# A change to a kernel

A Trainium2 kernel in raw Bass. Each change is traced through the code before it is run; then its result is given, and at the end why.

## The inputs

From the reference program:

~~~python
D_MODEL = 1024
BATCH = 1
SEQ = 2048
DEPTH = 1
DEC_BATCH = 8
DEC_SEQ = 16
PAST_LEN = 1024
CHUNK = 64
HG_HEADS = 4
HG_DK = 128
HG_DV = 128
HG_WIDTH = HG_HEADS * HG_DV
RW_HEADS = 8
RW_HEAD = 64
RW_WIDTH = RW_HEADS * RW_HEAD
MIX_WIDTH = HG_WIDTH + RW_WIDTH
HG_PROJ = 2 * HG_HEADS * HG_DK + 2 * HG_WIDTH
RW_PROJ = 3 * RW_WIDTH
IN_WIDTH = HG_PROJ + RW_PROJ
RW_DECAY_LORA = 64
RW_ICLR_LORA = 64
RW_VRES_LORA = 32
RW_GATE_LORA = 128
N_GROUPS = 4
EXPERTS_PER_GROUP = 8
N_EXPERTS = N_GROUPS * EXPERTS_PER_GROUP
TOP_K = 2
D_EXPERT = 512
MOE_BLOCK = 128
NORM_EPS = 1e-6
RW_GN_EPS = 64e-5
kernel_name = 'hybrid_hgrn2_rwkv7_hmoe_stream_step'
~~~

The reference program's inputs, by name, type and shape:

~~~text
x_prompt: float32 [1, 2048, 1024]
x_sample: float32 [8, 16, 1024]
state_hgrn: float32 [1, 8, 4, 128, 128]
state_rwkv: float32 [1, 8, 8, 64, 64]
state_shift: float32 [1, 8, 1024]
c_prompt: float32 [1, 1024]
c_sample: float32 [8, 1024]
w_ada: float32 [1, 1024, 6144]
b_ada: float32 [1, 6144]
norm_mix_w: float32 [1, 1024]
norm_ffn_w: float32 [1, 1024]
w_in: float32 [1, 1024, 3584]
w_out: float32 [1, 1024, 1024]
hg_lb_logits: float32 [1, 512]
hg_norm_w: float32 [1, 512]
rw_mu_proj: float32 [1, 1536]
rw_mu_lora: float32 [1, 3, 1024]
rw_w0: float32 [1, 512]
rw_w1: float32 [1, 1024, 64]
rw_w2: float32 [1, 64, 512]
rw_a0: float32 [1, 512]
rw_a1: float32 [1, 1024, 64]
rw_a2: float32 [1, 64, 512]
rw_g1: float32 [1, 1024, 128]
rw_g2: float32 [1, 128, 512]
rw_mu_vres: float32 [0, 1024]
rw_v0: float32 [0, 512]
rw_v1: float32 [0, 1024, 32]
rw_v2: float32 [0, 32, 512]
rw_kk: float32 [1, 512]
rw_ka: float32 [1, 512]
rw_rk: float32 [1, 8, 64]
rw_ln_w: float32 [1, 512]
rw_ln_b: float32 [1, 512]
router_g_w: float32 [1, 1024, 4]
router_g_b: float32 [1, 4]
router_e_w: float32 [1, 4, 1024, 8]
router_e_b: float32 [1, 4, 8]
w_gate: float32 [1, 32, 1024, 512]
w_up: float32 [1, 32, 1024, 512]
w_down: float32 [1, 32, 512, 1024]
final_norm_w: float32 [1024]
~~~

## The kernel

This version passes the check below. Parts that the changes do not touch are left out, as marked.

~~~python
# ... lines 1 to 3 stand in the diff
from concourse import mybir
from concourse.bass import ds
F32 = mybir.dt.float32
I32 = mybir.dt.int32
U32 = mybir.dt.uint32
ALU = mybir.AluOpType
ACT = mybir.ActivationFunctionType
AX = mybir.AxisListType
D = 1024
KD = D // 128
SEQ = 2048
NSEQ, DEC = 8, 16
T = SEQ + NSEQ * DEC
NT = T // 128
# ... lines 18 to 35 left out
N_RK, N_HK = 5, 10
# ... lines 37 to 47 left out
    return np.concatenate([x.astype(np.float32) for x in out + levels + levels_t], axis=1)
# ... lines 49 to 76 left out
def load_hk(eng, t, f, out, landed, parts=((0, N_HK),)):
# ... lines 78 to 81 left out
def project(nc, t, bonus, ends, normed, held, early):
    names = []
    with ExitStack() as ctx:
        def sb(name, shape, dt=F32):
            return ctx.enter_context(nc.sbuf_tensor("pj_" + name, shape, dt))
        sems = {}
        def ev(name):
            if name not in sems:
                sems[name] = sem_of(nc, names, "pj_" + name)
            return sems[name]
# ... lines 92 to 108 left out
        ident = held["ident"]
# ... lines 110 to 120 left out
        carry = sb("carry", [128, 3])
        stat = sb("stat", [128, 2, 4])
        one = sb("one", [128, 1])
        spare = rk[:, :, :].rearrange("p a b -> p (a b)").rearrange("p (a n) -> p a n", n=D)
# ... lines 125 to 201 left out
        def _(eng):
            eng.dma_start(ident[:, :], t["const"][:, 128 * C_ID:128 * C_ID + 128]).then_inc(ev("small_in"), 16)
# ... lines 204 to 271 left out
            for n, c, g in pairs():
# ... lines 273 to 275 left out
                rows = slice(N_RK * 128 * c, N_RK * 128 * (c + 1))
# ... lines 277 to 279 left out
                for s0, s1, ws in ((0, N_LEVELS, w), (N_LEVELS, N_HK, w)) if g < NG - 1 else ((0, low, w), (low, N_LEVELS, LAST), (N_LEVELS, N_HK, w)):
                    rows = slice((N_HK * c + s0) * 128, (N_HK * c + s1) * 128)
# ... lines 282 to 300 left out
        def _(eng):
# ... lines 302 to 411 left out
            for n, c, g in pairs():
# ... lines 413 to 423 left out
                if m is not None:
                    eng.wait_ge(ev("wt_in"), 32)
                    rows = hT_cols(m)
# ... lines 427 to 454 left out
        def _(eng):
# ... lines 456 to 527 left out
            for n, c, g in pairs():
                w, k0 = width(g), token(g)
                def scaled(out, bank, mu, name):
# ... lines 531 to 591 left out
        def _(eng):
            count = 0
            vstep = ev("vector_step")
            def step(ins):
                nonlocal count
                count += 1
                ins.then_inc(vstep, 1)
# ... lines 599 to 632 left out
            def keep_h(m):
# ... lines 634 to 639 left out
                for a in range(2):
                    dst = hT_cols(m)[:, 4 * a:4 * a + 4, :].rearrange("p k (s t) -> p k s t", s=NSEQ)
                    scale, shift = [mod_T[:, :, 32 * (2 * kind + a) + 1:32 * (2 * kind + a) + 9].unsqueeze(3).to_broadcast([128, 4, NSEQ, DEC]) for kind in (1, 0)]
# ... lines 643 to 691 left out
            def keep_bonus(n, c, g):
                eng.wait_ge(ev("bonus_made"), n + 1)
                for odd in range(2):
                    tiles = [ck // 2 for ck in chunks(g) if ck % 2 == odd]
                    q0, q1 = tiles[0] - chunks(g)[0] // 2, tiles[-1] + 1 - chunks(g)[0] // 2
                    rows = slice(64 * odd, 64 * odd + 64)
# ... lines 698 to 799 left out
def recur(nc, t, bonus, ends, normed, held, held_in, early):
    names = []
    names.extend(early.values())
    with ExitStack() as ctx:
        def sb(name, shape, dt=F32):
            return ctx.enter_context(nc.sbuf_tensor("re_" + name, shape, dt))
        sems = {}
        def ev(name):
            if name not in sems:
                sems[name] = sem_of(nc, names, "re_" + name)
            return sems[name]
# ... lines 811 to 814 left out
        rows = sb("rows", [128, 2, 512])
        ident = held["ident"][:, :]
# ... lines 817 to 951 left out
        def _(eng):
# ... lines 953 to 1028 left out
            def product(f, kind, banks, h, c):
                p, o = f % 2, 128 * (h // 2)
                rows = across(c) if kind == RK_B0 else chunk(c)
# ... lines 1032 to 1196 left out
            def quarter(g):
# ... lines 1198 to 1272 left out
            for pair in range(2):
                eng.wait_ge(ev("std_values"), 2)
                for n in range(2):
                    for h in range(8):
                        o = slice(256 * n + 64 * (h // 2), 256 * n + 64 * (h // 2) + 64)
                        for g in (2 * pair, 2 * pair + 1):
                            rows = quarter(g ^ 2)
# ... lines 1280 to 1288 left out
        def _(eng):
# ... lines 1290 to 1301 left out
            def keep_tok(f, n):
# ... lines 1303 to 1305 left out
                for c in range(2):
                    rows = across(c) if n == 1 else chunk(c)
# ... lines 1308 to 1387 left out
            eng.activation(rst[:, 2, :], rst[:, 2, :], ACT.Exp, scale=-0.5).then_inc(ev("y_root"), 1)
# ... lines 1389 to 1395 left out
        def _(eng):
            def finish_y(b):
                p = b % 2
                eng.wait_ge(ev("y_root"), b + 1)
                eng.tensor_tensor(heads(yc[:, :], 8), heads(yc[:, :], 8), rst[:, 2, :].unsqueeze(2).to_broadcast([128, 8, RW_N]), ALU.mult).then_inc(ev("y_step"), 1)
                eng.wait_ge(ev("y_step"), 3 * b + 1)
                eng.tensor_tensor(yc[:, :], yc[:, :], rows[:, 0, :], ALU.mult).then_inc(ev("y_step"), 1)
# ... lines 1403 to 1422 left out
            for n in range(2):
                cols = even[:, n, :]
                eng.tensor_tensor(qbd[n][:, :, :], qbb[p][:, :, :], cols.unsqueeze(1).to_broadcast([128, 4, 128]), ALU.mult).then_inc(ev("back_masked"), 1)
                eng.tensor_tensor(ard[n][:, :, :, :], rkf[TAIL % 3][:, :, RK_A0:RK_A1 + 1, :],
                                  cols.unsqueeze(1).unsqueeze(1).to_broadcast([128, 4, 2, 128]), ALU.mult).then_inc(ev("back_masked"), 1)
# ... lines 1428 to 1434 left out
        def _(eng):
            count = 0
            vstep = ev("vector_step")
            def step(ins):
                nonlocal count
                count += 1
                ins.then_inc(vstep, 1)
# ... lines 1442 to 1448 left out
            eng.sem_inc(ev("zeroed"), 1)
# ... lines 1450 to 1475 left out
            def mask_products(f, n):
# ... lines 1477 to 1481 left out
                for c in range(2):
                    rows = (across(c), chunk(c))[n // 2]
# ... lines 1484 to 1491 left out
            def mask_y(f, lv):
                eng.wait_ge(ev("y_made"), before(f, 5) + lv)
                for g in range(2):
                    src = P_C[:, 256 * g:256 * g + 256] if lv == 1 else (P_C, P_D)[g][:, 0:256]
                    eng.copy_predicated(every_other(Y[lv - 1], g), level_mask(C_LEVEL_T, lv).bitcast(U32).unsqueeze(1).to_broadcast([128, 4, CH]),
                                        heads(src, 4)).then_inc(ev("y_kept"), 1)
            def mask_score(f, n):
                eng.wait_ge(ev("score_made"), before(f, 7) + n + 1)
                src, out = heads(P_ST[:, 256:512], 4), att[f % 2][:, :, :]
                if n == 0:
                    eng.tensor_tensor(out, src, eye[:, :].unsqueeze(1).to_broadcast([128, 4, CH]), ALU.mult).then_inc(ev("scored"), 1)
                else:
                    eng.wait_ge(ev("scored"), before(f, 7) + n)
                    eng.copy_predicated(out, level_mask(C_LEVEL, n - 1).bitcast(U32).unsqueeze(1).to_broadcast([128, 4, CH]), src).then_inc(ev("scored"), 1)
            def keep_xtf(f):
                eng.wait_ge(ev("xtf_made"), f + 1)
                for g in range(2):
                    eng.tensor_tensor(every_other(XTF[f % 2], g), heads((P_A, P_B)[g][:, 256:512], 4),
                                      eye[:, :].unsqueeze(1).to_broadcast([128, 4, CH]), ALU.subtract).then_inc(ev("xtf_kept"), 1)
# ... lines 1511 to 1515 left out
            def o_scale(b):
# ... lines 1517 to 1520 left out
                eng.tensor_tensor(heads(mix[p][:, 0:512], 4), heads(P_O[:, :], 4), hst[:, 1, :].unsqueeze(2).to_broadcast([128, 4, 128]), ALU.mult).then_inc(ev("o_scaled"), 1)
# ... lines 1522 to 1525 left out
            def y_centre(b):
# ... lines 1527 to 1535 left out
                eng.tensor_tensor(by_parity(yc[:, :]), y8, mean.unsqueeze(3).to_broadcast([128, 2, 4, RW_N]), ALU.subtract).then_inc(ev("y_centred"), 1)
# ... lines 1537 to 1541 left out
            def y_bonus(b):
# ... lines 1543 to 1550 left out
                eng.tensor_tensor(vb[:, :], vb[:, :], rows[:, 1, :], ALU.add).then_inc(ev("bonus_ready"), 1)
# ... lines 1552 to 1631 left out
N_GROUPS, PER_GROUP = 4, 8
N_EXPERTS = N_GROUPS * PER_GROUP
TOP_K = 2
NR = N_GROUPS + N_EXPERTS
N_SMALL = 4 + N_GROUPS
D_EXPERT = 512
BLOCK = 32
# ... lines 1639 to 1645 stand in the diff
    for n in matrices:
        src = t[("w_gate", "w_up", "w_down")[n]][0, ds(e, 1)].rearrange("e (p k) n -> p (e k) n", p=128)
        eng.dma_start(gate_up[:, n, :, :] if n < 2 else down[:, :, :], src).then_inc(loaded[n], 16)
def merge(nc, t, expert, gates, wgu, wd, loaded, held, held_in, tables):
    names = []
    with ExitStack() as ctx:
        def sb(name, shape, dt=F32):
            return ctx.enter_context(nc.sbuf_tensor("merge_" + name, shape, dt))
        sems = {}
        def ev(name):
            if name not in sems:
                sems[name] = sem_of(nc, names, "merge_" + name)
            return sems[name]
        wr, wr_bias, ident, iota = [held[name] for name in ("wr", "wr_bias", "ident", "iota")]
        names.append(held_in)
        w = sb("w", [128, KD, D])
        maps = sb("maps", [128, 2, 3, D])
# ... lines 1663 to 1665 left out
        x1 = sb("x1", [128, 2, D])
        h2 = sb("h2", [128, 2, D])
# ... lines 1668 to 1675 left out
        pick = sb("pick", [128, N_GROUPS, PER_GROUP])
        es = sb("es", [128, PER_GROUP])
        ex = sb("ex", [128, 8])
        zeros = sb("zeros", [128, D])
# ... lines 1680 to 1685 left out
        def tiles(eng, body):
# ... lines 1687 to 1694 left out
        def _(eng):
            def at_tile(i, n):
                return n * 128 if i is None else i * 256 + n * 128
            def load_m(i, n):
                if n >= 2:
                    eng.wait_ge(ev("m_turned"), at(i, 2, n - 1))
                eng.dma_start(m_in[:, n % 2, :], t["mix"][ds(at_tile(i, n), 128), :]).then_inc(ev(f"m_in{n % 2}"), 16)
            def load_x(i, n):
                if i is None and n == NT - 1:
                    src = t["x_sample"].rearrange("b t d -> (b t) d")
                else:
                    src = t["x_prompt"][0, ds(at_tile(i, n), 128), :]
                eng.dma_start(x[:, n % 2, :], src).then_inc(ev(f"x_in{n % 2}"), 16)
            def body(i, n):
                p = n % 2
                eng.wait_ge(ev("x1_ready"), at(i, 2, n + 1))
                eng.dma_start(t["x1"][ds(at_tile(i, n), 128), :], x1[:, p, :]).then_inc(ev(f"x1_out{p}"), 16)
                if not (i is None and n + 3 > NT - 1):
                    load_m(i, n + 3)
# ... lines 1714 to 1724 stand in the diff
                            eng.dma_start(maps[DEC * s:DEC * s + DEC, 1, a, :],
                                          t["mods"][1 + s:2 + s, row * D:row * D + D].to_broadcast([DEC, D])).then_inc(ev("sample_maps_in"), 16)
                if i is None:
                    for e, matrix in {0: [(0, 0)], 1: [(0, 1)], NT - 3: [(0, 2), (1, 0)], NT - 2: [(1, 1)], NT - 1: [(1, 2)]}.get(n, []):
                        load_expert(eng, t, e, wgu[e], wd[e], loaded[e], [matrix])
            load_m(None, 0)
            load_m(None, 1)
            for half in range(2):
                for part in range(2):
                    k, c = slice(4 * part, 4 * part + 4), slice(512 * half, 512 * half + 512)
                    eng.dma_start(w[:, k, c], t["w_out"][0].rearrange("(k p) n -> p k n", p=128)[:, k, c]).then_inc(ev(f"w_in{half}{part}"), 16)
            load_x(None, 0)
            for n, row in enumerate((GATE1, SCALE2, SHIFT2)):
                eng.dma_start(maps[:, 0, n, :], t["mods"][0:1, row * D:row * D + D].to_broadcast([128, D])).then_inc(ev("maps_in"), 16)
            load_x(None, 1)
            load_m(None, 2)
            for n, c in enumerate((C_ID, C_CUM, C_ONES)):
                eng.dma_start(tables["const"][:, n, :], t["const"][:, 128 * c:128 * c + 128]).then_inc(ev("tables_in"), 16)
            eng.dma_start(tables["iota"][:, :], t["iota"]).then_inc(ev("tables_in"), 16)
# ... lines 1744 to 1750 stand in the diff
        @block.tensor
        def _(eng):
            def turn_m(i, n):
# ... lines 1754 to 1756 left out
                for k in range(KD):
                    ins = eng.transpose(PT0[:, k, :], m_in[:, n % 2, 128 * k:128 * k + 128], ident[:, :])
# ... lines 1759 to 1777 left out
            def logits(i, n):
# ... lines 1779 to 1783 left out
                for k in range(KD):
                    for c in range(2):
                        tokens = slice(64 * c, 64 * c + 64)
# ... lines 1787 to 1802 left out
        def _(eng):
# ... lines 1804 to 1819 left out
            def body(i, n):
# ... lines 1821 to 1825 left out
                if n >= 2:
                    eng.wait_ge(ev(f"h2_out{n % 2}"), at(i, 16, 16 * (n // 2)))
                    eng.wait_ge(ev("h2_turned"), at(i, 2, n - 1))
                eng.activation(h2[:, n % 2, :], x1[:, n % 2, :], ACT.Square, accum_out=stat[:, 0:1]).then_inc(ev("squared"), 1)
# ... lines 1830 to 1832 left out
                eng.activation(stat[:, 3:4], stat[:, 2:3], ACT.Exp, scale=-0.5).then_inc(ev("root_ready"), 1)
# ... lines 1834 to 1842 left out
        def _(eng):
            count = 0
            vstep = ev("vector_step")
            def step(ins):
                nonlocal count
                count += 1
                ins.then_inc(vstep, 1)
# ... lines 1850 to 1856 left out
            def norm(i, n):
# ... lines 1858 to 1865 left out
                eng.tensor_tensor(x1[:, p, :], PO[:, :, :].rearrange("p a b -> p (a b)"), m[:, 0, :], ALU.mult).then_inc(ev("out_read"), 1)
                eng.wait_ge(ev("out_read"), at(i, 2, n + 1))
                eng.wait_ge(ev(f"x_in{p}"), at(i, 16, 16 * (n // 2 + 1)))
                eng.tensor_tensor(x1[:, p, :], x1[:, p, :], x[:, p, :], ALU.add).then_inc(ev("x1_ready"), 1)
                eng.wait_ge(ev("squared"), at(i, 2, n + 1))
                eng.tensor_scalar(stat[:, 1:2], stat[:, 0:1], 1.0 / D, NORM_EPS, ALU.mult, ALU.add).then_inc(ev("var_ready"), 1)
# ... lines 1872 to 1874 left out
                eng.tensor_tensor(h2[:, p, :], h2[:, p, :], m[:, 2, :], ALU.add).then_inc(ev("h2_ready"), 1)
# ... lines 1876 to 1924 left out
            eng.memset(zeros[:, :], 0.0).then_inc(ev("zeros_made"), 1)
# ... lines 1926 to 1930 left out
def experts(nc, t, expert, gates, wgu, wd, loaded, tables):
    names = []
    with ExitStack() as ctx:
        def sb(name, shape, dt=F32):
            return ctx.enter_context(nc.sbuf_tensor("moe_" + name, shape, dt))
        sems = {}
        def ev(name):
            if name not in sems:
                sems[name] = sem_of(nc, names, "moe_" + name)
            return sems[name]
        NA = NT * TOP_K
        names += loaded[0] + loaded[1]
        KE = D_EXPERT // 128
# ... lines 1944 to 1953 stand in the diff
        blocks_f = sb("blocks_f", [128, 2, N_EXPERTS])
        first_f = sb("first_f", [128, N_EXPERTS])
# ... lines 1956 to 1971 stand in the diff
        sg = sb("sg", [128, 128])
        hid = sb("hid", [128, 128])
        hT = sb("hT", [128, KE, BLOCK])
        y = [sb(f"y{p}", [128, 256]) for p in range(2)]
        PTY = ctx.enter_context(nc.psum_tensor("moe_PTY", [128, 2, 512], F32))
        PG = ctx.enter_context(nc.psum_tensor("moe_PG", [128, 2, 512], F32))
        PH = ctx.enter_context(nc.psum_tensor("moe_PH", [128, 2, 512], F32))
# ... lines 1979 to 1990 stand in the diff
        PLACE_GROUPS = ((0, 9), (9, 17), (17, 26), (26, NA))
        def total(eng):
            return eng.value_load(table[0:1, N_EXPERTS // 2:N_EXPERTS // 2 + 1], min_val=MIN_BLOCKS * N_EXPERTS, max_val=MAX_BLOCKS)
        def blocks_of_pair(eng, i):
            packed = eng.value_load(table[0:1, ds(i, 1)], min_val=0, max_val=PACK * PACK * (MAX_BLOCKS + 1) - 1)
            return packed // (PACK * PACK), packed // PACK % PACK, packed % PACK
        with nc.Block() as block:
            @block.sync
            def _(eng):
                def load_pair(i):
                    before, first, second = blocks_of_pair(eng, i - 1)
                    for p in range(2):
                        done = before + first if p == 0 else before + first + second
                        eng.wait_ge(ev("gu_made"), done)
                        load_expert(eng, t, i * 2 + p, wgu[p], wd[p], loaded[p], range(2))
# ... lines 2006 to 2025 stand in the diff
                    eng.dma_start(dst, out[n % 3]).then_inc(ev(f"out{n % 3}"), 16)
                for p in range(3):
                    eng.wait_ge(ev(f"out{p}"), 16 * len(range(p, NT, 3)))
            @block.vector
            def _(eng):
                count = 0
                vstep = ev("vector_step")
                def step(ins):
                    nonlocal count
                    count += 1
                    ins.then_inc(vstep, 1)
                    eng.wait_ge(vstep, count)
# ... lines 2038 to 2043 left out
                eng.sem_inc(ev("member_ready"), 1)
# ... lines 2045 to 2071 left out
                eng.sem_inc(ev("table_ready"), 1)
# ... lines 2073 to 2079 left out
                step(eng.tensor_copy(dest[:, :, :], dest_f[:, :, :]))
                flat = dest[:, :, :].rearrange("p a b -> p (a b)")
                step(eng.tensor_scalar(block_i[:, :], flat, 5, None, ALU.logical_shift_right))
                step(eng.tensor_copy(block_f[:, :], block_i[:, :]))
                step(eng.scalar_tensor_tensor(place[:, :], block_f[:, :], -float(BLOCK), dest_f[:, :, :].rearrange("p a b -> p (a b)"),
                                              ALU.mult, ALU.add))
                for a0, a1 in PLACE_GROUPS:
                    a, n_a = slice(a0, a1), a1 - a0
# ... lines 2088 to 2112 stand in the diff
                eng.wait_ge(ev("gathered0"), 16)
                turn_x(0)
                n_pairs = total(eng) // 2
                with eng.Fori(0, n_pairs) as i:
                    for p in range(2):
                        g = i * 2 + p
                        eng.wait_ge(ev(f"gathered{1 - p}"), i * 16 + (16 + 16 * p))
                        eng.wait_ge(ev("gu_made"), g + 1)
                        turn_x(1 - p)
# ... lines 2122 to 2132 stand in the diff
                        eng.wait_ge(ev(f"out{n % 3}"), 16 * (n // 3))
# ... lines 2134 to 2143 stand in the diff
                    if n >= 2:
                        normalise(n - 2)
                normalise(NT - 2)
                normalise(NT - 1)
            @block.scalar
# ... lines 2149 to 2159 stand in the diff
                    for p in range(2):
# ... lines 2161 to 2181 stand in the diff
                        eng.wait_ge(ev("final_ready"), n - 2)
                    eng.activation(squares, sums[n % 3], ACT.Square, accum_out=m[:, 0:1]).then_inc(ev("final_squared"), 1)
                    eng.wait_ge(ev("final_squared"), n + 1)
                    eng.activation(m[:, 1:2], m[:, 0:1], ACT.Ln, scale=1.0 / D, bias=eps[:, :]).then_inc(ev("final_log"), 1)
                    eng.wait_ge(ev("final_log"), n + 1)
                    eng.activation(m[:, 2:3], m[:, 1:2], ACT.Exp, scale=-0.5).then_inc(ev("final_root"), 1)
            @block.gpsimd
            def _(eng):
                eng.memset(eps[:, :], NORM_EPS).then_inc(ev("eps_ready"), 1)
                eng.wait_ge(ev("table_ready"), 1)
                n_blocks = total(eng)
                eng.wait_ge(ev("rows_ready"), 1)
# ... lines 2194 to 2229 stand in the diff
                by_expert = member[:, :, :].rearrange("p n e -> p e n")
                for h, experts_of in enumerate((slice(0, CUT), slice(CUT, N_EXPERTS))):
# ... lines 2232 to 2238 stand in the diff
                        ins = eng.matmul(PH[32 * q:32 * q + 32, 0, 0:MAX_BLOCKS + 1], is_place[:, n, :], is_block[:, n, :], start=(n < 4), stop=(n >= NA - 4))
# ... lines 2240 to 2245 stand in the diff
                    eng.wait_ge(ev("hid_ready"), g + 1)
                    for k in range(KD):
                        for q in range(4):
                            ins = eng.matmul(PG[32 * q:32 * q + 32, 0, 0:256].rearrange("p (a b) -> p a b", a=2), xT[:, k, :], wgu[p][:, :, k, 128 * q:128 * q + 128],
                                             start=(k == 0), stop=(k == KD - 1))
                    ins.then_inc(ev("gu_made"), 1)
                def down(g, p):
                    eng.wait_ge(ev("hT_made"), g)
                    eng.wait_ge(ev("y_kept"), g + 1)
# ... lines 2255 to 2258 left out
                    ins.then_inc(ev("y_made"), 1)
# ... lines 2260 to 2265 left out
                def next_expert(g, i, p):
                    for matrix in range(2):
                        eng.wait_ge(loaded[p][matrix], i * 16 + 16)
                    eng.sem_inc(ev("expert_begun"), 1)
# ... lines 2270 to 2272 left out
                    eng.sem_inc(ev("down_begun"), 1)
# ... lines 2274 to 2280 left out
                with eng.Fori(1, N_EXPERTS // 2) as i:
                    before, first, second = blocks_of_pair(eng, i)
                    next_expert(before, i, 0)
                    rest_of_expert(before, first, 0)
                    next_expert(before + first, i, 1)
# ... lines 2286 to 2305 stand in the diff
    holding = ExitStack()
    shapes = {"wr": [KD, NR], "wr_bias": [NR], "ident": [128], "iota": [N_EXPERTS]}
    held = {name: holding.enter_context(nc.sbuf_tensor(f"held_{name}", [128] + shape, F32, side="right")) for name, shape in shapes.items()}
    held_in = nc.alloc_semaphore("held_in")
    early = {name: nc.alloc_semaphore(f"early_{name}") for name in ("rk0", "rk1", "hk0")}
    with nc.sbuf_tensor("bonus", [128, NT, 8], F32) as bonus, nc.sbuf_tensor("ends", [128, 2, 4, N_ENDS], F32) as ends, \
            nc.sbuf_tensor("normed", [128, KD, 1 + T], F32) as normed:
        project(nc, t, bonus, ends, normed, held, early)
        recur(nc, t, bonus, ends, normed, held, held_in, early)
    with nc.sbuf_tensor("expert", [128, NT, TOP_K], F32) as expert, nc.sbuf_tensor("gates", [128, NT, TOP_K], F32) as gates:
        with ExitStack() as ctx:
            wgu = [ctx.enter_context(nc.sbuf_tensor(f"wgu{p}", [128, 2, KD, D_EXPERT], F32)) for p in range(2)]
            wd = [ctx.enter_context(nc.sbuf_tensor(f"wd{p}", [128, D_EXPERT // 128, D], F32)) for p in range(2)]
# ... lines 2319 to 2321 left out
            merge(nc, t, expert, gates, wgu, wd, loaded, held, held_in, tables)
            holding.close()
            experts(nc, t, expert, gates, wgu, wd, loaded, tables)
SCRATCH = {
    "mods": ((1 + NSEQ, ADA), F32),
    "rk": ((4 * N_RK * 128, T), F32),
    "hk": ((4 * N_HK * 128, T), F32),
# ... lines 2329 to 2336 stand in the diff
    ("new_hgrn_p", (1, 1, HG_HEADS, 128, 128)), ("new_rwkv_p", (1, 1, RW_HEADS, RW_N, RW_N)), ("shift_p", (1, 1, D)),
    ("new_hgrn_s", (1, NSEQ, HG_HEADS, 128, 128)), ("new_rwkv_s", (1, NSEQ, RW_HEADS, RW_N, RW_N)), ("shift_s", (1, NSEQ, D)),
]
# ... lines 2340 to 2345 left out
def shape_constants():
    tok = np.arange(128)[:, None] + 128 * np.arange(NT)[None, :]
    return {
        "const": constants(),
        "reset": resets(),
# ... lines 2351 to 2357 stand in the diff
    from concourse.bass_utils import run_bass_kernel_spmd
    nc = bacc.Bacc("TRN2", target_bir_lowering=False, num_devices=1)
    arrays, t = {}, {}
    given = {name: np.ascontiguousarray(inputs[name]) for name in INPUTS}
# ... lines 2362 to 2365 left out
    for name, (shape, dt) in SCRATCH.items():
        t[name] = nc.dram_tensor(f"scratch_{name}", shape, dt, kind="Internal").ap()
    for name, shape in OUTPUTS:
# ... lines 2369 to 2372 left out
~~~

## The check

Each version is built for the chip and then run in the instruction-level simulator with its race detector on. The run must end, and the outputs must be finite and agree with the reference within bounds. A version can fail by a data race, a semaphore race, a deadlock, NaN or inf, wrong values, a read of memory that it has not written, or a refusal by the build. The simulator fills memory that was never written with NaN and refuses most reads of bytes that still belong to an earlier tile.

## Change 1, to the kernel above

~~~diff
--- before.py
+++ after.py
@@ -1,3 +1,4 @@
+import math
 from contextlib import ExitStack
 import numpy as np
 import concourse.bass as bass
@@ -1639,7 +1640,6 @@
 MIN_BLOCKS = 2
 MAX_BLOCKS = T * TOP_K // BLOCK + MIN_BLOCKS * N_EXPERTS
 N_IOTA = 256
-N_KEPT = 12
 PACK = 128
 LOWEST = -3.0e38
 def load_expert(eng, t, e, gate_up, down, loaded, matrices=range(3)):
@@ -1714,11 +1714,12 @@
                 if not (i is None and n + 2 > NT - 1):
                     load_x(i, n + 2)
                 eng.wait_ge(ev("h2_ready"), at(i, 2, n + 1))
-                eng.dma_start(t["h2"][ds(at_tile(i, n), 128), :], h2[:, p, :]).then_inc(ev(f"h2_out{p}"), 16)
+                eng.dma_start(t["h2"][ds(at_tile(i, n) + BLOCK, 128), :], h2[:, p, :]).then_inc(ev(f"h2_out{p}"), 16)
                 if i is None and n == 0:
                     eng.wait_ge(ev("zeros_made"), 1)
-                for part in range(3):
-                    eng.dma_start(t["y_rows"][ds(at_tile(i, n) * 3 + 128 * part, 128), :], zeros[:, :]).then_inc(ev("zeros_out"), 16)
+                    for name in ("h2", "acc"):
+                        eng.dma_start(t[name][0:BLOCK, :], zeros[0:BLOCK, :]).then_inc(ev("zeros_out"), 16)
+                eng.dma_start(t["acc"][ds(at_tile(i, n) + BLOCK, 128), :], zeros[:, :]).then_inc(ev("zeros_out"), 16)
                 if i is None and n < 2:
                     for s in range(4 * n, 4 * n + 4):
                         for a, row in enumerate((GATE1, SCALE2, SHIFT2)):
@@ -1744,7 +1745,7 @@
             eng.dma_start(tables["tokens"][:, :, :].rearrange("p a b -> p (a b)"), t["token_ids"]).then_inc(ev("tables_in"), 16)
             tiles(eng, body)
             eng.wait_ge(ev("tables_in"), 80)
-            eng.wait_ge(ev("zeros_out"), 16 * 3 * NT)
+            eng.wait_ge(ev("zeros_out"), 16 * (2 + NT))
             for p in range(2):
                 eng.wait_ge(ev(f"x1_out{p}"), 16 * ((NT + 1 - p) // 2))
                 eng.wait_ge(ev(f"h2_out{p}"), 16 * ((NT + 1 - p) // 2))
@@ -1944,10 +1945,18 @@
         const, iota, tokens = [tables[name] for name in ("const", "iota", "tokens")]
         quarters = sb("quarters", [128, 4, BLOCK])
         of_quarters = sb("of_quarters", [128, MAX_BLOCKS + 1])
-        onehot = sb("onehot", [128, NT, TOP_K, N_EXPERTS])
-        member = sb("member", [128, NT, N_EXPERTS])
+        tiles = sb("tiles", [128, 3 + NT, D])
+        used = 0
+        def part(*shape):
+            nonlocal used
+            size = math.prod(shape)
+            flat = tiles[:, :, :].rearrange("p a n -> p (a n)")[:, used:used + size]
+            used += size
+            return flat
+        onehot = part(NT, TOP_K, N_EXPERTS).rearrange("p (a b e) -> p a b e", a=NT, b=TOP_K)
+        member = part(NT, N_EXPERTS).rearrange("p (a e) -> p a e", a=NT)
         CUT = 512 // NT
-        carry = sb("carry", [128, N_EXPERTS, NT])
+        carry = part(N_EXPERTS, NT).rearrange("p (e a) -> p e a", a=NT)
         blocks_i = sb("blocks_i", [128, N_EXPERTS], I32)
         odd = sb("odd", [128, 2], I32)
         odd_f = sb("odd_f", [128, 1])
@@ -1956,16 +1965,22 @@
         table = sb("table", [128, N_EXPERTS // 2 + 1], I32)
         dest_f = sb("dest_f", [128, NT, TOP_K])
         dest = sb("dest", [128, NT, TOP_K], I32)
+        of_gates = sb("of_gates", [128, MAX_BLOCKS + 1])
+        gate_rows = sb("gate_rows", [128, MAX_BLOCKS + 1])
+        gate_row = sb("gate_row", [128, 2])
+        to_row = sb("to_row", [128, 2], I32)
         block_i = sb("block_i", [128, NA], I32)
         block_f = sb("block_f", [128, NA])
         place = sb("place", [128, NA])
-        is_place = sb("is_place", [128, NA, BLOCK])
-        is_block = sb("is_block", [128, NA, MAX_BLOCKS + 1])
+        is_place = part(NA, BLOCK).rearrange("p (a b) -> p a b", b=BLOCK)
+        gate_place = part(NA, BLOCK).rearrange("p (a b) -> p a b", b=BLOCK)
+        is_block = part(NA, MAX_BLOCKS + 1).rearrange("p (a b) -> p a b", b=MAX_BLOCKS + 1)
         rows = sb("rows", [128, MAX_BLOCKS + 4], I32)
         row = sb("row", [128, 4], I32)
         share = sb("share", [128, 4])
-        x1 = sb("x1", [128, N_KEPT, D])
+        x1, maps = tiles[:, 3:3 + NT, :], tiles[:, 0:3, :]
         quarter = sb("quarter", [128, 1])
+        unused = sb("unused", [128, 1])
         restart = sb("restart", [128, N_EXPERTS, NT])
         xg = [sb(f"xg{p}", [128, 256]) for p in range(2)]
         xT = sb("xT", [128, KD, BLOCK])
@@ -1979,12 +1994,9 @@
         PY = PTY[:, 1, 0:256]
         within = PG[:, :, :].rearrange("p a b -> p (a b)")[:, 0:NT * N_EXPERTS].rearrange("p (n e) -> p n e", e=N_EXPERTS)
         ident = const[:, 0, :]
-        N_PICK = 6
-        maps = is_block[:, :, :].rearrange("p a b -> p (a b)")[:, 0:3 * D].rearrange("p (a n) -> p a n", a=3)
         spare = [wgu[p][:, a, 2 * k:2 * k + 2, :].rearrange("p k n -> p (k n)") for p in range(2) for a in range(2) for k in range(KD // 2)]
-        pick = [spare[2 * n:2 * n + 2] for n in range(N_PICK)]
-        out, squares = spare[2 * N_PICK:2 * N_PICK + 3], spare[2 * N_PICK + 3]
-        xs = [x1[:, n, :] if n < N_KEPT else wd[(n - N_KEPT) // 4][:, (n - N_KEPT) % 4, :] for n in range(NT)]
+        spare += [wd[p][:, k, :] for p in range(2) for k in range(KE)]
+        added, out, squares = spare[0:NT], spare[NT:NT + 3], spare[NT + 3]
         mean = sb("mean", [128, 3, 4])
         eps = sb("eps", [128, 1])
         sums = [bank[:, :, :].rearrange("p a n -> p (a n)") for bank in (PTY, PG, PH)]
@@ -2006,20 +2018,18 @@
                         eng.wait_ge(ev("y_made"), done + 1)
                         load_expert(eng, t, i * 2 + p, wgu[p], wd[p], loaded[p], range(2, 3))
                 eng.wait_ge(ev("table_ready"), 1)
-                with eng.Fori(1, 1 + N_KEPT) as i:
+                with eng.Fori(1, N_EXPERTS // 2) as i:
                     load_pair(i)
                     eng.dma_start(x1[:, ds(i - 1, 1), :].rearrange("p a n -> p (a n)"), t["x1"][ds(i * 128 - 128, 128), :]).then_inc(ev("x1_in"), 16)
-                with eng.Fori(1 + N_KEPT, N_EXPERTS // 2) as i:
-                    load_pair(i)
-                eng.wait_ge(ev("rows_made"), 1)
+                for n in range(N_EXPERTS // 2 - 1, NT):
+                    eng.dma_start(x1[:, n, :], t["x1"][128 * n:128 * n + 128, :]).then_inc(ev("x1_in"), 16)
                 eng.dma_start(maps[:, 0, :], t["mods"][0:1, GATE2 * D:GATE2 * D + D].to_broadcast([128, D])).then_inc(ev("maps_in"), 16)
                 eng.dma_start(maps[:, 2, :], t["final_norm_w"].rearrange("(o n) -> o n", o=1).to_broadcast([128, D])).then_inc(ev("maps_in"), 16)
                 for s in range(NSEQ):
                     eng.dma_start(maps[DEC * s:DEC * s + DEC, 1, :], t["mods"][1 + s:2 + s, GATE2 * D:GATE2 * D + D].to_broadcast([DEC, D])).then_inc(ev("sample_map_in"), 16)
-                eng.wait_ge(ev("x1_in"), 16 * N_KEPT)
-                eng.wait_ge(ev("y_made"), total(eng) + 1)
-                for n in range(N_KEPT, NT):
-                    eng.dma_start(xs[n], t["x1"][128 * n:128 * n + 128, :]).then_inc(ev("rest_in"), 16)
+                eng.wait_ge(ev("scattered"), total(eng) * 16 + 32)
+                for n in range(NT):
+                    eng.dma_start(added[n], t["acc"][BLOCK + 128 * n:BLOCK + 128 * n + 128, :]).then_inc(ev(f"added_in{n}"), 16)
                 for n in range(NT):
                     eng.wait_ge(ev("final_ready"), n + 1)
                     dst = t["y_prompt"][0, 128 * n:128 * n + 128, :] if n < NT - 1 else t["y_sample"].rearrange("b t d -> (b t) d")
@@ -2088,25 +2098,37 @@
                     nb = MAX_BLOCKS + 1
                     step(eng.tensor_tensor(is_block[:, a, :], iota[:, 0:nb].unsqueeze(1).to_broadcast([128, n_a, nb]),
                                            block_f[:, a].unsqueeze(2).to_broadcast([128, n_a, nb]), ALU.is_equal))
-                    step(eng.tensor_tensor(is_place[:, a, :], iota[:, 0:BLOCK].unsqueeze(1).to_broadcast([128, n_a, BLOCK]),
+                    step(eng.tensor_tensor(gate_place[:, a, :], iota[:, 0:BLOCK].unsqueeze(1).to_broadcast([128, n_a, BLOCK]),
                                            place[:, a].unsqueeze(2).to_broadcast([128, n_a, BLOCK]), ALU.is_equal))
-                    step(eng.tensor_tensor(is_place[:, a, :], is_place[:, a, :],
+                    step(eng.tensor_tensor(is_place[:, a, :], gate_place[:, a, :],
                                            tokens[:, :, :].rearrange("p a b -> p (a b)")[:, a].unsqueeze(2).to_broadcast([128, n_a, BLOCK]), ALU.mult))
                     eng.sem_inc(ev("places_ready"), 1)
-                step(eng.tensor_scalar(dest[:, :, :], dest_f[:, :, :], float(BLOCK), None, ALU.add))
+                    step(eng.tensor_tensor(gate_place[:, a, :], gate_place[:, a, :],
+                                           gates[:, :, :].rearrange("p a b -> p (a b)")[:, a].unsqueeze(2).to_broadcast([128, n_a, BLOCK]), ALU.mult))
+                    eng.sem_inc(ev("gates_placed"), 1)
                 step(eng.tensor_tensor(quarter[:, :], const[:, 1, BLOCK - 1:BLOCK], const[:, 1, 2 * BLOCK - 1:2 * BLOCK], ALU.add))
                 step(eng.tensor_tensor(quarter[:, :], quarter[:, :], const[:, 1, 3 * BLOCK - 1:3 * BLOCK], ALU.add))
                 step(eng.tensor_scalar(quarter[:, :], quarter[:, :], -1.0, 3.0, ALU.mult, ALU.add))
+                step(eng.scalar_tensor_tensor(unused[:, :], quarter[:, :], 1.0 - 4 * BLOCK, tokens[:, 0, 0:1], ALU.mult, ALU.add))
+                step(eng.tensor_scalar(unused[:, :], unused[:, :], -4.0 * BLOCK, None, ALU.add))
+                step(eng.tensor_copy(rows[:, 0:1], unused[:, :]))
+                step(eng.memset(y[0][:, :], 0.0))
                 step(eng.memset(PY, 0.0))
                 eng.wait_ge(ev("quarters_made"), 1)
                 step(eng.tensor_copy(of_quarters[:, :], PH[:, 0, 0:MAX_BLOCKS + 1]))
                 eng.sem_inc(ev("quarters_kept"), 1)
                 eng.wait_ge(ev("rows_made"), 1)
-                step(eng.tensor_scalar(rows[:, 0:MAX_BLOCKS + 1], PG[:, 0, 0:MAX_BLOCKS + 1], 4.0, quarter[:, :], ALU.mult, ALU.add))
+                step(eng.tensor_scalar(rows[:, 1:MAX_BLOCKS + 2], PG[:, 0, 0:MAX_BLOCKS + 1], quarter[:, :], unused[:, :], ALU.add, ALU.max))
                 eng.sem_inc(ev("rows_ready"), 1)
-                def keep_y(g, p, stored):
+                eng.wait_ge(ev("gates_made"), 1)
+                step(eng.tensor_copy(of_gates[:, :], PH[:, 1, 0:MAX_BLOCKS + 1]))
+                eng.sem_inc(ev("gates_kept"), 1)
+                eng.wait_ge(ev("gates_spread"), 1)
+                step(eng.tensor_copy(gate_rows[:, :], PG[:, 1, 0:MAX_BLOCKS + 1]))
+                eng.sem_inc(ev("gate_rows_ready"), 1)
+                def keep_y(g, p):
                     eng.wait_ge(ev("y_made"), g)
-                    eng.wait_ge(ev(f"y{p}_out"), stored * 64 + 64)
+                    eng.wait_ge(ev("y_free"), g)
                     eng.tensor_copy(y[p][:, :], PY[:, :]).then_inc(ev("y_kept"), 1)
                 def turn_x(p):
                     eng.transpose(xT[:, :, :], xg[p][:, :].rearrange("p (i k) -> p k i", k=KD)).then_inc(ev("xT_made"), 1)
@@ -2122,11 +2144,12 @@
                         eng.wait_ge(ev("sigmoid_made"), g + 1)
                         eng.tensor_tensor(sg[:, :], sg[:, :], PG[:, 0, 0:128], ALU.mult).then_inc(ev("silu_made"), 1)
                         eng.wait_ge(ev("silu_made"), g + 1)
-                        eng.tensor_tensor(hid[:, :], sg[:, :], PG[:, 0, 128:256], ALU.mult).then_inc(ev("hid_ready"), 1)
-                        keep_y(g + 1, 1 - p, i)
+                        eng.wait_ge(ev("gate_row_ready"), g + 1)
+                        eng.scalar_tensor_tensor(hid[:, :], sg[:, :], gate_row[:, p:p + 1], PG[:, 0, 128:256], ALU.mult, ALU.mult).then_inc(ev("hid_ready"), 1)
+                        keep_y(g + 1, 1 - p)
                         eng.wait_ge(ev("hid_ready"), g + 2)
                         eng.transpose(hT[:, :, :], hid[:, :].rearrange("p (i k) -> p k i", k=KE)).then_inc(ev("hT_made"), 1)
-                keep_y(n_pairs * 2 + 1, 1, n_pairs)
+                keep_y(n_pairs * 2 + 1, 1)
                 def normalise(n):
                     eng.wait_ge(ev("final_root"), n + 1)
                     if n >= 3:
@@ -2134,10 +2157,8 @@
                     eng.scalar_tensor_tensor(out[n % 3], sums[n % 3], mean[:, n % 3, 2:3], maps[:, 2, :], ALU.mult, ALU.mult).then_inc(ev("final_ready"), 1)
                 eng.wait_ge(ev("maps_in"), 32)
                 for n in range(NT):
-                    a, b = pick[n % N_PICK]
-                    eng.wait_ge(ev("scaled"), n + 1)
-                    eng.scalar_tensor_tensor(a, b, gates[:, n, 1:2], a, ALU.mult, ALU.add).then_inc(ev("rows_summed"), 1)
-                    eng.wait_ge(ev("rows_summed"), n + 1)
+                    a = added[n]
+                    eng.wait_ge(ev(f"added_in{n}"), 16)
                     if n == NT - 1:
                         eng.wait_ge(ev("sample_map_in"), 16 * NSEQ)
                     eng.tensor_tensor(a, a, maps[:, n // (NT - 1), :], ALU.mult).then_inc(ev("rows_gated"), 1)
@@ -2149,11 +2170,6 @@
             def _(eng):
                 eng.preload_act_table_set("sigmoid_and_others")
                 eng.wait_ge(ev("table_ready"), 1)
-                def store_y(g, p):
-                    eng.wait_ge(ev("y_kept"), g + 2)
-                    for n in range(4):
-                        eng.dma_start(t["y_rows"][ds(g * BLOCK, BLOCK), 256 * n:256 * n + 256], y[p][32 * n:32 * n + 32, :]).then_inc(ev(f"y{p}_out"), 16)
-                    eng.sem_inc(ev("store_begun"), 1)
                 n_blocks = total(eng)
                 n_pairs = n_blocks // 2
                 with eng.Fori(0, n_pairs) as i:
@@ -2161,21 +2177,9 @@
                         g = i * 2 + p
                         eng.wait_ge(ev("gu_made"), g + 1)
                         eng.activation(sg[:, :], PG[:, 0, 0:128], ACT.Sigmoid).then_inc(ev("sigmoid_made"), 1)
-                        store_y(g, 1 - p)
-                store_y(n_pairs * 2, 1)
-                eng.wait_ge(ev("y0_out"), n_pairs * 64 + 64)
-                eng.wait_ge(ev("y1_out"), n_pairs * 64 + 128)
-                eng.sem_inc(ev("all_stored"), 1)
                 eng.preload_act_table_set("natural_log_exp_and_others")
-                def scale(n):
-                    eng.wait_ge(ev(f"picked{n % N_PICK}"), 32 * (n // N_PICK + 1))
-                    a = pick[n % N_PICK][0]
-                    eng.activation(a, a, ACT.Copy, scale=gates[:, n, 0:1]).then_inc(ev("scaled"), 1)
                 eng.wait_ge(ev("eps_ready"), 1)
-                scale(0)
                 for n in range(NT):
-                    if n + 1 < NT:
-                        scale(n + 1)
                     m = mean[:, n % 3, :]
                     eng.wait_ge(ev("sum_ready"), n + 1)
                     if n >= 3:
@@ -2194,36 +2198,47 @@
                 def gather(p):
                     eng.sem_inc(ev("gather_begun"), 1)
                     eng.indirect_dma_start(xg[p][:, :], None, t["h2"].rearrange("t (q c) -> (t q) c", q=4), bass.IndirectOffsetOnAxis(ap=row[:, p:p + 1], axis=0)).then_inc(ev(f"gathered{p}"), 16)
+                def scatter(p):
+                    eng.sem_inc(ev("scatter_begun"), 1)
+                    eng.indirect_dma_start(t["acc"].rearrange("t (q c) -> (t q) c", q=4), bass.IndirectOffsetOnAxis(ap=to_row[:, p:p + 1], axis=0), y[p][:, :], None,
+                                           compute_op=ALU.add).then_inc(ev("scattered"), 16)
                 for p in range(2):
-                    eng.tensor_copy(row[:, p:p + 1], rows[:, p:p + 1]).then_inc(ev("row_ready"), 1)
+                    eng.tensor_copy(row[:, p:p + 1], rows[:, p + 1:p + 2]).then_inc(ev("row_ready"), 1)
                     eng.wait_ge(ev("row_ready"), p + 1)
                     gather(p)
+                eng.tensor_copy(to_row[:, 0:1], rows[:, 0:1]).then_inc(ev("to_row_ready"), 1)
+                eng.wait_ge(ev("to_row_ready"), 1)
+                scatter(0)
+                eng.wait_ge(ev("gate_rows_ready"), 1)
                 n_pairs = n_blocks // 2
                 with eng.Fori(0, n_pairs) as i:
                     for p in range(2):
                         eng.wait_ge(ev(f"gathered{p}"), i * 16 + 16)
-                        eng.tensor_copy(row[:, p:p + 1], rows[:, ds(i * 2 + (p + 2), 1)]).then_inc(ev("row_ready"), 1)
+                        eng.tensor_copy(row[:, p:p + 1], rows[:, ds(i * 2 + (p + 3), 1)]).then_inc(ev("row_ready"), 1)
                         eng.wait_ge(ev("row_ready"), i * 2 + (p + 3))
                         eng.wait_ge(ev("xT_made"), i * 2 + (p + 1))
                         gather(p)
+                        eng.wait_ge(ev("hid_ready"), i * 2 + (p + 1))
+                        eng.tensor_copy(gate_row[:, p:p + 1], gate_rows[:, ds(i * 2 + p, 1)]).then_inc(ev("gate_row_ready"), 1)
+                        eng.wait_ge(ev("scattered"), i * 32 + (16 * p + 16))
+                        eng.sem_inc(ev("y_free"), 1)
+                        eng.tensor_copy(to_row[:, 1 - p:2 - p], rows[:, ds(i * 2 + p, 1)]).then_inc(ev("to_row_ready"), 1)
+                        eng.wait_ge(ev("to_row_ready"), i * 2 + (p + 2))
+                        eng.wait_ge(ev("y_kept"), i * 2 + (p + 2))
+                        scatter(1 - p)
                 for p in range(2):
                     eng.wait_ge(ev(f"gathered{p}"), n_pairs * 16 + 16)
-                eng.wait_ge(ev("all_stored"), 1)
-                eng.sem_inc(ev("pick_begun"), 1)
-                for n in range(NT):
-                    if n >= N_PICK:
-                        eng.wait_ge(ev("sum_ready"), n - N_PICK + 1)
-                    for j in range(TOP_K):
-                        eng.indirect_dma_start(pick[n % N_PICK][j], None, t["y_rows"][:, :], bass.IndirectOffsetOnAxis(ap=dest[:, n, j:j + 1], axis=0)).then_inc(ev(f"picked{n % N_PICK}"), 16)
-                for p in range(N_PICK):
-                    eng.wait_ge(ev(f"picked{p}"), 32 * len(range(p, NT, N_PICK)))
+                eng.wait_ge(ev("scattered"), n_pairs * 32 + 16)
+                eng.tensor_copy(to_row[:, 1:2], rows[:, ds(n_pairs * 2, 1)]).then_inc(ev("to_row_ready"), 1)
+                eng.wait_ge(ev("to_row_ready"), n_pairs * 2 + 2)
+                eng.wait_ge(ev("y_kept"), n_pairs * 2 + 2)
+                scatter(1)
             @block.tensor
             def _(eng):
                 eng.wait_ge(ev("member_ready"), 1)
                 for name in ("hid_ready", "y_made", "y_kept"):
                     eng.sem_inc(ev(name), 1)
-                for p in range(2):
-                    eng.sem_inc(ev(f"y{p}_out"), 64)
+                eng.sem_inc(ev("y_free"), 1)
                 flat = member[:, :, :].rearrange("p a e -> p (a e)")
                 eng.matmul(PG[:, 0, :], const[:, 1, :], flat[:, 0:512], start=True, stop=True)
                 eng.matmul(PG[:, 1, 0:32], const[:, 1, :], flat[:, 512:544], start=True, stop=True)
@@ -2232,7 +2247,16 @@
                     n = NT * (experts_of.stop - experts_of.start)
                     ins = eng.matmul(PTY[:, h, 0:n].rearrange("p (e n) -> p e n", n=NT), const[:, 2, :], by_expert[:, experts_of, :], start=True, stop=True)
                 ins.then_inc(ev("counted"), 1)
+                def gates_of(g):
+                    eng.wait_ge(ev("gates_placed"), g + 1)
+                    for n in range(*PLACE_GROUPS[g]):
+                        q = n % 4
+                        ins = eng.matmul(PH[32 * q:32 * q + 32, 1, 0:MAX_BLOCKS + 1], gate_place[:, n, :], is_block[:, n, :], start=(n < 4), stop=(n >= NA - 4))
+                    if g == len(PLACE_GROUPS) - 1:
+                        ins.then_inc(ev("gates_made"), 1)
                 for g, (a0, a1) in enumerate(PLACE_GROUPS):
+                    if g > 1:
+                        gates_of(g - 2)
                     eng.wait_ge(ev("places_ready"), g + 1)
                     for n in range(a0, a1):
                         q = n % 4
@@ -2240,6 +2264,10 @@
                 ins.then_inc(ev("quarters_made"), 1)
                 eng.wait_ge(ev("quarters_kept"), 1)
                 eng.matmul(PG[:, 0, 0:MAX_BLOCKS + 1], quarters[:, :, :].rearrange("p a b -> p (a b)"), of_quarters[:, :], start=True, stop=True).then_inc(ev("rows_made"), 1)
+                gates_of(len(PLACE_GROUPS) - 2)
+                gates_of(len(PLACE_GROUPS) - 1)
+                eng.wait_ge(ev("gates_kept"), 1)
+                eng.matmul(PG[:, 1, 0:MAX_BLOCKS + 1], quarters[:, :, :].rearrange("p a b -> p (a b)"), of_gates[:, :], start=True, stop=True).then_inc(ev("gates_spread"), 1)
                 eng.wait_ge(ev("rows_ready"), 1)
                 def gate_up(g, p):
                     eng.wait_ge(ev("xT_made"), g + 1)
@@ -2286,20 +2314,18 @@
                     rest_of_expert(before + first, second, 1)
                 n_blocks = total(eng)
                 down(n_blocks, 1)
-                eng.wait_ge(ev("all_stored"), 1)
-                eng.wait_ge(ev("x1_in"), 16 * N_KEPT)
+                eng.wait_ge(ev("y_kept"), n_blocks + 2)
+                eng.wait_ge(ev("x1_in"), 16 * NT)
                 for n in range(NT):
-                    if n == N_KEPT:
-                        eng.wait_ge(ev("rest_in"), 16 * (NT - N_KEPT))
                     if n >= 3:
                         eng.wait_ge(ev("final_ready"), n - 2)
                     for h in range(2):
                         o = slice(512 * h, 512 * h + 512)
-                        eng.matmul(sums[n % 3][:, o], ident, xs[n][:, o], start=True, stop=False)
+                        eng.matmul(sums[n % 3][:, o], ident, x1[:, n, o], start=True, stop=False)
                     eng.wait_ge(ev("rows_gated"), n + 1)
                     for h in range(2):
                         o = slice(512 * h, 512 * h + 512)
-                        ins = eng.matmul(sums[n % 3][:, o], ident, pick[n % N_PICK][0][:, o], start=False, stop=True)
+                        ins = eng.matmul(sums[n % 3][:, o], ident, added[n][:, o], start=False, stop=True)
                     ins.then_inc(ev("sum_ready"), 1)
     finish(nc, names)
 def program(nc, t):
@@ -2329,8 +2355,8 @@
     "tm": ((T, 1536), F32),
     "mix": ((T, D), F32),
     "x1": ((T, D), F32),
-    "h2": ((T, D), F32),
-    "y_rows": ((3 * 128 * NT, D), F32),
+    "h2": ((BLOCK + T, D), F32),
+    "acc": ((BLOCK + T, D), F32),
 }
 OUTPUTS = [
     ("y_prompt", (1, SEQ, D)), ("y_sample", (NSEQ, DEC, D)),
@@ -2351,7 +2377,7 @@
         "even": np.stack([np.broadcast_to((np.arange(128) // DEC % 2 == n), (128, 128)) for n in range(2)], axis=1).reshape(128, 256).astype(np.float32),
         "even_row": np.stack([np.arange(128) // DEC % 2 == n for n in range(2)], axis=1).astype(np.float32),
         "iota": np.broadcast_to(np.arange(N_IOTA, dtype=np.float32), (128, N_IOTA)).copy(),
-        "token_ids": np.repeat(tok, TOP_K, axis=1).astype(np.float32),
+        "token_ids": np.repeat(4 * (BLOCK + tok), TOP_K, axis=1).astype(np.float32),
     }
 def kernel(**inputs):
     import concourse.bacc as bacc
~~~

### Trace

1. Inventory, in diff order.
- `math` is imported and `N_KEPT` goes.
- merge: `h2` stores shift by `BLOCK`; `acc` and rows 0:32 of `h2` and `acc` are zeroed; `zeros_out` becomes 16*(2+NT).
- experts: one `tiles` [128, 20, 1024] holds onehot, member, carry, is_place, gate_place, is_block, then `maps` and `x1`. New small tiles: of_gates, gate_rows, gate_row, to_row, unused.
- `spare` gains `wd`; `added` has 17 slices.
- sync: x1 loads and `added_in{n}`. Vector: gate placement, rows, `y_free`, gated `hid`. Scalar: stores and `scale` removed.
- gpsimd: accumulating scatter. PE: `gates_of`, final sums. Scratch shapes and `token_ids` change.

2. Does `tiles` hold its parts? NT=17, NA=34, MAX_BLOCKS=136+64=200. Sizes: 1088+544+544+1088+1088+34*201=6834, total 11186 of 20480 elements. The old separate tiles took 89,544 bytes; `tiles` takes 81,920 and the new small ones 1,628. Space shrinks.

3. Can `x1` or `maps` overwrite parts still in use? `x1` slot 0 begins at element 3072, inside is_place. The first x1 DMA follows `load_pair(1)`, which waits `gu_made` >= `before + first`, at least 2. PE increments it only after `eng.wait_ge(ev("rows_ready"), 1)`, issued after all `gates_of` matmuls, and the PSUM and TensorE pages of the Trainium skill say matmuls complete in program order. Vector's last writes to the parts precede `gates_placed`, which PE awaited. `maps` comes later on sync. All ordered.

4. x1 counts: Fori 1..15 loads tiles 0..14, then 15 and 16, 17 loads; PE waits 16*17. The full total is awaited, so no partial count can mislead.

5. Zeroing: tile 0 issues two 32-row DMAs, each of 17 tiles one more, 19*16=304 = 16*(2+17). The last h2 tile covers 2080..2207 of 2208 rows. Acc rows are 0..31 and 32..2207, all written and awaited before experts.

6. Row numbers. Tokens are 4*(32+tok). With quarter q=p//32, `unused` = q*(1-128)+(128+4p)-128 = 4(p%32)+q, in 0..127. An occupied place gives at least 128+q, an empty one gives q, and `max` with unused picks properly. Row 4*(32+tok)+q of the 256-wide view is token tok's q-th column slice, matching PY's quadrants. The two pointer scalars are both fp32. `rows` columns 1..201 are written, and 0 from `unused`.

7. Does the gather read an unwritten column? Index 2i+p+3 reaches n_blocks+2. With experts padded to a small minimum, real totals are likely well below 200. The tile is 204 wide and the largest index is 202. The exact rounding lines are left out; with 4352 assignments, a total at 200 is not indicated by any printed line.

8. Gates. `gates_of` writes PH bank 1: each quadrant has its first `start` at n=0..3 and stops at n=30..33. Vector reads PH bank 0 for quarters, a different bank. The spread writes PG bank 1, where `within` had 32 columns; vector read those before placing, and PE waits `gates_kept`. Vector copies PG bank 1, and PE's `gate_up` writes PG bank 0. No collision, which the Trainium skill's PSUM page would make an error for a shared bank and quadrant.

9. Startup order: PE issues rows_made, gates_of(2), (3), gates_made; vector goes rows_ready, gates_kept; PE spreads, then passes rows_ready. `gates_placed` reaches 4 before vector waits `quarters_made`. No circle.

10. Block pipeline. Counts start at hid_ready=1, y_made=1, y_kept=1, y_free=1. Block g=0: vector keeps zeroed PY into y[1], y_kept=2; gpsimd scatters y[1] with rows column 0. At g, vector keeps block g-1 into y[1-p], and gpsimd uses column g, which is block g-1. Final: column n_blocks with y[1], y_kept=n_blocks+2. Indices and data agree.

11. Scatter counts: the initial scatter makes 16. g=0 waits 16, g=1 waits 32, g=2 waits 48. Final wait n_pairs*32+16, then +16 gives total*16+32, sync's number. Only one scatter is in flight, so the DMA page's warnings on shared semaphores and on accumulates to the same bytes are met. Within one scatter a token occurs once per expert, and empty places have distinct rows 0..127.

12. Is y reused early? keep at g waits y_free >= g+1. At g=1 it needs gpsimd's inc of g=0, after scattered>=16, so y[0] is free. At g=2 it needs scattered>=32, so y[1] is free. The last keep needs scattered>=n_pairs*32, covering y[1]'s previous scatter. PE's initial inc precedes gpsimd's through rows_ready.

13. Deadlock? Vector at g waits gate_row_ready g+1. gpsimd gives it after xT_made g+1 and hid_ready g+1, both from vector's block g-1, and before waiting y_kept g+2. Its previous block needed y_kept g+1, again block g-1. PE's `down(g)` needs y_kept g+1. Acyclic. gate_row column p was last read by block g-2, closed by hid_ready. to_row is rewritten only after `scattered`, with to_row_ready 1, then g+2, then n_blocks+2.

14. Gating: hid partition 32q+m holds token m, and gate_rows repeats across quadrants, so scaling before the linear down projection equals scaling after. `scalar_tensor_tensor` has one PSUM input, legal.

15. Finale. spare has 16+8=24 slices: added 0..16, out 17..19, squares 20. Loads into them follow the last scatter, hence y_kept and the last `down`. PE's first sum into PTY waits y_kept n_blocks+2; PG's last readers precede it. Each added slice has its own semaphore, then rows_gated. Scratch reads in acc are all written.

16. Weighing: no fault survives. The riskiest access is the read-modify-write scatter into `acc` and its y buffer, closed by `eng.wait_ge(ev("scattered"), i * 32 + (16 * p + 16))`; next is `x1` over the masks, closed by `gu_made`. The forecast is a pass, with residual doubt on left-out lines and builder acceptance of the scatter.

Verdict before the run: it passes the check (chance of passing: 84 in 100).

### Result

The version passed the check. It also gave the right result on a Trainium2 chip.

## Why change 1 passed

A near version failed with a semaphore race:

~~~text
SemaphoreRace: DVE (I-19607) waits for semaphore $113 moe_added_in0 >= 16, which can be met by SP (I-19327) (incremented it to 16) and also by SP (I-19335) (incremented it to 48): on hardware the wait may pass after either.
~~~

From that version to this one:

~~~diff
--- before.py
+++ after.py
@@ -2030,5 +2030,5 @@
                 eng.wait_ge(ev("scattered"), total(eng) * 16 + 32)
                 for n in range(NT):
-                    eng.dma_start(added[n], t["acc"][BLOCK + 128 * n:BLOCK + 128 * n + 128, :]).then_inc(ev(f"added_in{n % 4}"), 16)
+                    eng.dma_start(added[n], t["acc"][BLOCK + 128 * n:BLOCK + 128 * n + 128, :]).then_inc(ev(f"added_in{n}"), 16)
                 for n in range(NT):
                     eng.wait_ge(ev("final_ready"), n + 1)
@@ -2159,5 +2159,5 @@
                 for n in range(NT):
                     a = added[n]
-                    eng.wait_ge(ev(f"added_in{n % 4}"), 16 * (n // 4 + 1))
+                    eng.wait_ge(ev(f"added_in{n}"), 16)
                     if n == NT - 1:
                         eng.wait_ge(ev("sample_map_in"), 16 * NSEQ)
~~~

The easy place to break is the final load of `acc`. Sync issues all 17 DMAs of `added[n]` after one wait on `scattered`, with nothing between them, and vector consumes them one by one. The DMA page of the Trainium skill states that a DMA's 16 counts come from engines finishing independently, that completion is not FIFO, and that each in-flight slot needs its own semaphore. Here `ev(f"added_in{n}")` receives one DMA only, so `eng.wait_ge(ev(f"added_in{n}"), 16)` means that slice has landed.

The near version used `added_in{n % 4}` with `16 * (n // 4 + 1)`. Semaphore 0 then served n = 0, 4, 8, 12 and 16 together. The message says that DVE's wait on `moe_added_in0 >= 16` can be met by SP I-19327, which brought it to 16, or by I-19335, which brought it to 48. These are likely the loads for n = 0 and n = 8, the first and third increments. Vector could have scaled `added[0]` by `maps` before its data arrived.

The accumulating scatters share one semaphore safely. `eng.wait_ge(ev("scattered"), i * 32 + (16 * p + 16))` demands every earlier scatter's full count before the next is issued: 16, 32, 48 for g = 0, 1, 2. That wait also orders the read-modify-writes of `acc`.

The trace in hindsight. Step 15 reached the point that the near version's run isolates: "Each added slice has its own semaphore". It gave that half a line, without saying that 17 loads are in flight at once, and step 16 ranked other accesses as riskier. Steps 11 to 13 carried the rest, and their counts recompute, including the final `total*16+32`. Step 7 rested on left-out rounding lines: its "well below 200" is a guess, and a total of 200 would make the gather copy column 202. Step 8's "vector read those before placing" and step 14's repetition across quadrants also rest on left-out lines. The passing run settles these doubts for the tested input only; the chip run gave the right result there.

To carry over. When several DMAs are issued without waits between them, check that each one consumed separately has its own semaphore, or that any shared one is awaited at the full total of all DMAs on it that are not ordered after that wait or after the increments it counts.
